# A change to a kernel

A Trainium2 kernel in Tile. Each change is traced through the code before it is run; then its result is given, and at the end why.

## The inputs

From the reference program:

~~~python
D_MODEL = 1024
BATCH = 1
SEQ = 256
DEPTH = 1
DEC_BATCH = 8
DEC_SEQ = 4
PAST_LEN = 256
PAGE_SIZE = 128
HEAD_DIM = 64
N_HEADS_SB = 8
N_HEADS_MOBA = 8
SB_WIDTH = N_HEADS_SB * HEAD_DIM
MOBA_WIDTH = N_HEADS_MOBA * HEAD_DIM
IN_WIDTH = 3 * SB_WIDTH + 3 * MOBA_WIDTH + 2 * D_MODEL
ROPE_DIM = HEAD_DIM // 4
ROPE_THETA = 500000.0
SB_Q_BLOCK = 128
MOBA_BLOCK = 256
MOBA_TOPK = 3
MOBA_Q_CHUNK = 16
N_GROUPS = 4
EXPERTS_PER_GROUP = 4
N_EXPERTS = N_GROUPS * EXPERTS_PER_GROUP
TOP_K_IN_GROUP = 2
D_EXPERT = 256
NORM_EPS = 1e-6
POOL_NUM = 5
POOL_DEN = 4
kernel_name = "stickbreak_moba_hiermoe_decode_step"
_drawn_inputs = setup_inputs
def setup_inputs(seed: int = 0) -> dict:
    key = jax.random.key(seed)
    ks = jax.random.split(key, 24)
    n_pages = PAST_LEN // PAGE_SIZE
    n_phys = (DEC_BATCH * n_pages * POOL_NUM) // POOL_DEN
    f32 = jnp.float32
    nrm = lambda k, shape, scale: jax.random.normal(k, shape, f32) * scale
    pool_shape = (DEPTH, n_phys, PAGE_SIZE, N_HEADS_SB, HEAD_DIM)
    pool_shape_m = (DEPTH, n_phys, PAGE_SIZE, N_HEADS_MOBA, HEAD_DIM)
    perm = jax.random.permutation(ks[6], n_phys)
    page_table = perm[:DEC_BATCH * n_pages].reshape(DEC_BATCH, n_pages).astype(jnp.int32)
    return {
        "x_prompt": nrm(ks[0], (BATCH, SEQ, D_MODEL), 1.0),
        "x_sample": nrm(ks[1], (DEC_BATCH, DEC_SEQ, D_MODEL), 1.0),
        "cache_sb_k": nrm(ks[2], pool_shape, 1.0),
        "cache_sb_v": nrm(ks[3], pool_shape, 1.0),
        "cache_moba_k": nrm(ks[4], pool_shape_m, 1.0),
        "cache_moba_v": nrm(ks[5], pool_shape_m, 1.0),
        "page_table": page_table,
        "g_mix": 1.0 + nrm(ks[7], (DEPTH, D_MODEL), 0.01),
        "w_in": nrm(ks[8], (DEPTH, D_MODEL, IN_WIDTH), D_MODEL ** -0.5),
        "w_proj_sb": nrm(ks[9], (DEPTH, SB_WIDTH, D_MODEL), SB_WIDTH ** -0.5),
        "w_proj_moba": nrm(ks[10], (DEPTH, MOBA_WIDTH, D_MODEL), MOBA_WIDTH ** -0.5),
        "w_out": nrm(ks[11], (DEPTH, D_MODEL, D_MODEL), D_MODEL ** -0.5),
        "g_ffn": 1.0 + nrm(ks[12], (DEPTH, D_MODEL), 0.01),
        "w_router_group": nrm(ks[13], (DEPTH, D_MODEL, N_GROUPS), D_MODEL ** -0.5),
        "b_router_group": nrm(ks[14], (DEPTH, N_GROUPS), 0.01),
        "w_router_expert": nrm(ks[15], (DEPTH, D_MODEL, N_EXPERTS), D_MODEL ** -0.5),
        "b_router_expert": nrm(ks[16], (DEPTH, N_EXPERTS), 0.01),
        "w_expert_gate": nrm(ks[17], (DEPTH, N_EXPERTS, D_MODEL, D_EXPERT), D_MODEL ** -0.5),
        "w_expert_up": nrm(ks[18], (DEPTH, N_EXPERTS, D_MODEL, D_EXPERT), D_MODEL ** -0.5),
        "w_expert_down": nrm(ks[19], (DEPTH, N_EXPERTS, D_EXPERT, D_MODEL), D_EXPERT ** -0.5),
        "g_final": 1.0 + nrm(ks[20], (D_MODEL,), 0.01),
    }
def setup_inputs(seed=0):
    import zlib
    import numpy as np
    out = dict(_drawn_inputs(seed))
    spreads = {}
    factors = {'b_router_expert': 6.313, 'g_final': 5.893}
    for name, (base, spread) in spreads.items():
        noise = np.random.default_rng([zlib.crc32(name.encode()), seed]).standard_normal(out[name].shape)
        drawn = base * np.exp(spread * noise) if base else spread * noise
        out[name] = __import__('jax').numpy.asarray(drawn.astype(out[name].dtype))
    for name, factor in factors.items():
        out[name] = (out[name] * factor).astype(out[name].dtype)
    return out
~~~

## The kernel

This version passes the check below. Parts that the changes do not touch are left out, as marked.

~~~python
from collections import deque
import numpy as np
import concourse.bass as bass
import concourse.tile as tile
from concourse import mybir
F32 = mybir.dt.float32
F32R = mybir.dt.float32r
BF16 = mybir.dt.bfloat16
I32 = mybir.dt.int32
AF = mybir.ActivationFunctionType
ALU = mybir.AluOpType
AX = mybir.AxisListType
PSUM = bass.MemoryType.PSUM
DRAM = bass.MemoryType.DRAM
D = 1024
NP_, NS = 256, 32
NT = NP_ + NS
NB, NQ = 8, 4
NH, HD = 8, 64
PAGE = 128
NPHYS = 20
NE, FE = 16, 256
CAP = 64
EPS = 1e-6
NEG = -1e30
TW = (128, 128, 32)
def const_blob():
    p = np.arange(128)
    cols = {}
    cols["ident"] = np.eye(128)
    cols["strict"] = np.where(p[None, :] < p[:, None], 0.0, NEG)
    cols["incl"] = np.where(p[None, :] <= p[:, None], 0.0, NEG)
    b, q = p // 32, p % 4
    c = np.arange(32)
    for g in range(2):
        same = (c[None, :] // 4) == (b[:, None] + 4 * g)
        cols[f"ns{g}"] = np.where(same & (c[None, :] % 4 < q[:, None]), 0.0, NEG)
        cols[f"ni{g}"] = np.where(same & (c[None, :] % 4 <= q[:, None]), 0.0, NEG)
    half = 8
    inv = np.float32(500000.0) ** (-np.arange(half, dtype=np.float32) / np.float32(half))
    for t in range(3):
        pos = (t * 128 + p if t < 2 else NP_ + p % 4).astype(np.float32)
        ang = (pos[:, None] * inv[None, :].astype(np.float32)).astype(np.float32)
        co, si = np.cos(ang), np.sin(ang)
        cols[f"rope{t}"] = np.concatenate([co, co, -si, si], axis=1)
# ... lines 46 to 58 stand in the diff
        at[k] = (off, off + v.shape[1])
        off += v.shape[1]
        parts.append(v)
# ... lines 62 to 68 stand in the diff
        self.dense = deque()
        self.streams = []
    def spawn(self, gen, delay=0.0):
        self.streams.append([self.now + delay, gen])
    def add(self, gen):
        self.dense.append(gen)
    def step_dense(self):
        while self.dense:
            try:
                self.now += next(self.dense[0])
                return True
            except StopIteration:
                self.dense.popleft()
        return False
    def run(self, drain_dense=True):
        while True:
            for st in self.streams:
                if st[0] <= self.now:
                    try:
                        cost, lat = next(st[1])
                        self.now += cost
                        st[0] = self.now + lat
                    except StopIteration:
                        self.streams.remove(st)
                    break
            else:
                if not self.streams and not drain_dense:
                    return
                if self.step_dense():
                    continue
                if not self.streams:
                    return
                self.now = min(st[0] for st in self.streams)
def build(tc, I, O):
    nc = tc.nc
    V = nc.vector
    mm = nc.tensor.matmul
    cst = tc.alloc_tile_pool(name="cst", bufs=1)
    wp = tc.alloc_tile_pool(name="wp", bufs=3)
    gx = tc.alloc_tile_pool(name="gx", bufs=1)
    at = tc.alloc_tile_pool(name="at", bufs=1)
    ps = tc.alloc_tile_pool(name="ps", bufs=4, space=PSUM)
    dr = tc.alloc_tile_pool(name="dr", bufs=1, space=DRAM)
    order = tc.manual_schedule(engines={mybir.EngineType.PE})
# ... lines 113 to 141 stand in the diff
    newmask = [[bfc[:, 384 + 64 * g + 32 * x:384 + 64 * g + 32 * x + 32] for g in range(2)] for x in range(2)]
    rst1 = cst.tile([128, 128 + NT], F32, name="rst1")
    nc.gpsimd.memset(rst1, 1.0)
    nc.gpsimd.memset(rst1[:, 127:128], 0.0)
    rst, ones = rst1[:, 0:384], rst1[:, 128:128 + NT]
# ... lines 147 to 153 stand in the diff
    def rstd_of(ss, out, n):
        nc.scalar.activation(out, ss, AF.Ln, bias=epst[:n], scale=1.0 / D)
        nc.scalar.activation(out, out, AF.Exp, scale=-0.5)
    xT = gx.tile([128, 8, NT], F32, name="xT")
    xTh = gx.tile([128, 8, NT], F32R, tag="th", name="xTh")
# ... lines 159 to 169 stand in the diff
                nc.tensor.transpose(pv[:, k, :], xsrc[t][:, (4 * kk + k) * 128:(4 * kk + k + 1) * 128], ident[:n, :n])
            ks = slice(4 * kk, 4 * kk + 4)
            nc.scalar.copy(xT[:, ks, cols], pv)
            xg = at.tile([128, 4, 128], F32, tag="KT", name=f"xg{t}_{kk}", bufs=4)
# ... lines 174 to 188 stand in the diff
        V.tensor_scalar_mul(rb8, rb, 0.125)
    raws = {}
    def raw(key, parts):
        if key not in raws:
            t = wp.tile([128, 8, 256], F32, tag="raw", name=f"raw{key}")
            for (k0, k1, src) in parts:
                nc.sync.dma_start(t[:, k0:k1, :], src)
            raws[key] = t
        return raws[key]
    def split(src, name):
        h = wp.tile([128, 8, 128], F32R, tag="wh", name=f"h{name}")
        nc.scalar.copy(h, src)
        l = wp.tile([128, 8, 128], F32R, tag="wl", name=f"l{name}")
        V.tensor_sub(l, src, h.bitcast(F32))
        return h, l
    def held(name, h, l, k0, nk, mh, ml, o):
        for k in range(k0, k0 + nk):
            mm(o, h[:, k, :], mh[:, k, :], start=(k == k0), stop=False)
            mm(o, h[:, k, :], ml[:, k, :], start=False, stop=False)
            mm(o, l[:, k, :], mh[:, k, :], start=False, stop=(k == k0 + nk - 1))
            yield 370.0
    w_in = I["w_in"].rearrange("(k p) c -> p k c", p=128)
    def g1(ct, fin):
        c = ct // 2
        r = raw(f"i{c}", [(0, 8, w_in[:, :, c * 256:(c + 1) * 256])])
        h, l = split(r[:, :, (ct % 2) * 128:(ct % 2) * 128 + 128], f"i{ct}")
        pt = P("mm", f"g{ct}")
        yield from held(f"i{ct}", h, l, 0, 8, xTh, xTl, pt[:, 0:NT])
# ... lines 217 to 220 left out
    for i in range(3):
        t = at.tile([128, 384], F32, name=f"pad{i}")
        nc.gpsimd.memset(t[:, NT:384], 0.0)
        pad.append(t)
# ... lines 225 to 232 left out
    def store(dp, ds, j, nt):
        js = slice(j * 128, (j + 1) * 128)
        nc.sync.dma_start(O[dp].rearrange("(t p) c -> p t c", p=128)[:, :, js], nt[:, 0:2, :])
        nc.sync.dma_start(O[ds][:, js], nt[0:32, 2, :])
    def done(x):
        S[x]["left"] -= 1
        if S[x]["left"] == 0:
            drv.spawn(prompt_attn(x))
            start_sample(x)
    def start_sample(x):
# ... lines 243 to 251 left out
        drv.spawn(sample_attn(x), 2000)
    def to_nat(src, name):
        pt = P("at", f"nt{name}")
        pv = pt[:, 0:384].rearrange("p (t c) -> p t c", t=3)
        for t in range(3):
            nc.tensor.transpose(pv[:, t, :], src[:, t * 128:(t + 1) * 128], ident)
        return pv
    def k_plain(x, j):
        kT = S[x]["kT"]
        pt = P("at", f"ntk{x}{j}")
        pv = pt[:, 0:384].rearrange("p (t c) -> p t c", t=3)
        for t in range(3):
            nc.tensor.transpose(pv[:TW[t], t, :], kT[:, j, t * 128:t * 128 + TW[t]], ident)
        nt = at.tile([128, 3, 128], F32, tag="nat", name=f"nk{x}{j}", bufs=4)
        nc.any.tensor_copy(nt[:, 0:2, :], pv[:, 0:2, :])
        nc.any.tensor_copy(nt[0:32, 2, :], pv[0:32, 2, :])
        store(names[x][0], names[x][2], j, nt)
        done(x)
        yield 270.0, 0.0
    def v_plain(x, j, src):
        pv = to_nat(src, f"v{x}{j}")
        vn = S[x]["vn"][:, :, j * 128:(j + 1) * 128]
        nc.any.tensor_copy(vn, pv)
        store(names[x][1], names[x][3], j, vn)
        done(x)
        yield 330.0, 0.0
    rope_t = cc("rope0")[:, 0:1]
    r0 = AT["rope0"][0]
    rope_t = blob[:, r0:r0 + 96].rearrange("p (t c) -> p t c", t=3)
    def roped(x, j, src, isq):
        pv = to_nat(src, f"r{isq}{j}")
        nt = at.tile([128, 3, 128], F32, tag="nat", name=f"nr{isq}{j}", bufs=4)
        nc.any.tensor_copy(nt, pv)
# ... lines 285 to 287 left out
        G = nc.gpsimd
        G.tensor_mul(a, v[:, :, :, 0:16], rope_t[:, :, None, 0:16].broadcast_to([128, 3, 2, 16]))
        G.tensor_mul(b[:, :, :, 0:8], v[:, :, :, 8:16], rope_t[:, :, None, 16:24].broadcast_to([128, 3, 2, 8]))
        G.tensor_mul(b[:, :, :, 8:16], v[:, :, :, 0:8], rope_t[:, :, None, 24:32].broadcast_to([128, 3, 2, 8]))
# ... lines 292 to 294 left out
        yield 330.0, 2500.0
        pt = P("at", f"rt{isq}{j}")
        for t in range(3):
            n = TW[t]
            nc.tensor.transpose(pt[:, t * 128:t * 128 + n], nt[:n, t, :], ident[:n, :n])
        if isq:
            V.tensor_scalar_mul(S[x]["qT"][:, j, :], pt[:, 0:NT], 0.125)
        else:
            nc.any.tensor_copy(S[x]["kT"][:, j, :], pt[:, 0:NT])
        done(x)
        yield 270.0, 0.0
# ... lines 306 to 337 left out
        t = at.tile([128, 384], F32, tag="t1", name=f"t1{name}", bufs=2)
# ... lines 339 to 343 left out
        V.tensor_tensor_scan(out=t[:, :w][:, ::-1], data0=resets[:, ::-1], data1=s[:, :w][:, ::-1],
                             initial=0.0, op0=ALU.mult, op1=ALU.add)
# ... lines 346 to 359 left out
    def prompt_attn(x):
# ... lines 361 to 377 left out
        for i in range(9):
# ... lines 379 to 386 left out
            wait = max(0.0, t0[h] + lat - drv.now)
            if wait:
                yield 0.0, wait
# ... lines 390 to 395 left out
            if h % 2 == 0:
                po[j] = P("po", f"po{x}{j}")
            mm(po[j][lo:lo + 64, 0:256], vn[:, 0, h * 64:(h + 1) * 64], aT[:, 0:256], start=True, stop=False)
            mm(po[j][lo:lo + 64, 128:256], vn[:, 1, h * 64:(h + 1) * 64], aT[:, 256:384], start=False, stop=True)
            if h % 2 == 1:
                nc.any.tensor_copy(oT[:, 4 * x + j, 0:256], po[j][:, 0:256])
            yield 640.0, 0.0
    def pages(src, b, name):
        t = at.tile([128, 1024], F32, tag="pg", name=name, bufs=5)
        nc.gpsimd.indirect_dma_start(out=t, out_offset=None, in_=src,
                                     in_offset=bass.IndirectOffsetOnAxis(ap=pidx[:, b:b + 1], axis=0),
                                     bounds_check=NPHYS * PAGE // 2 - 1, oob_is_err=False)
        return t.rearrange("p (c d) -> p c d", c=2)
    def sample_attn(x):
        ck, cv = (I["cache_sb_k"], I["cache_sb_v"]) if x == 0 else (I["cache_moba_k"], I["cache_moba_v"])
        kT, vn, Qb = S[x]["kT"], S[x]["vn"], S[x]["Qb"]
        for G in range(2):
            pt = P("ss", f"ss{x}{G}")
            for j in range(4):
                mm(pt[:, 256:NT], Qb[:, j, 4 * G:4 * G + 4, :, :].rearrange("p b h q -> p (b h q)"), kT[:, j, 256:NT],
                   start=(j == 0), stop=False)
            mm(pt[:, 256:NT], identb, newmask[x][G], start=False, stop=True)
            yield 500.0, 0.0
            KT = []
            for bb in range(4):
# ... lines 421 to 423 left out
                for c in range(2):
                    pk = P("at", f"pk{x}{b}{c}")
                    pv = pk.rearrange("p (j t) -> p j t", j=4)
                    for j in range(4):
                        nc.tensor.transpose(pv[:, j, :], kp[:, c, j * 128:(j + 1) * 128], ident)
                    nc.any.tensor_copy(kt[:, :, c::2], pv)
                    yield 440.0, 700.0
                KT.append(kt)
            for j in range(4):
                for bb in range(4):
                    mm(pt[32 * bb:32 * bb + 32, 0:256], Qb[:, j, 4 * G + bb, :, :].rearrange("p h q -> p (h q)"),
                       KT[bb][:, j, :], start=(j == 0), stop=(j == 3))
            yield 1900.0, 0.0
            if x == 0:
                a = soft_sb(pt[:, 0:NT], NT, ones, f"s{x}{G}")
                yield 0.0, 4500.0
            else:
                a = soft_mx(pt, [(0, NT)], f"s{x}{G}")
                yield 0.0, 3000.0
            pa = P("at", f"pas{x}{G}")
            for c in range(2):
                nc.tensor.transpose(pa[:, c * 128:(c + 1) * 128], a[:, c:256:2], ident)
            nc.tensor.transpose(pa[0:32, 256:384], a[:, 256:NT], ident)
            aT = at.tile([128, 384], F32, tag="t3", name=f"aTs{x}{G}", bufs=2)
            nc.any.tensor_copy(aT[:, 0:256], pa[:, 0:256])
            nc.any.tensor_copy(aT[0:32, 256:384], pa[0:32, 256:384])
            yield 330.0, 1200.0
            po = P("at", f"pos{x}{G}")
            mm(po, aT[0:32, 256:384], vn[0:32, 2, :], start=True, stop=False)
            vps = [pages(cv, 4 * G + bb, f"vp{x}{G}{bb}") for bb in range(4)]
            for c in range(2):
                for bb in range(4):
                    mm(po[32 * bb:32 * bb + 32, :], aT[:, c * 128 + 32 * bb:c * 128 + 32 * bb + 32], vps[bb][:, c, :],
                       start=False, stop=(c == 1))
            om = at.tile([128, 512], F32, tag="om", name=f"om{x}{G}")
            V.tensor_mul(om.rearrange("p (h d) -> p h d", d=HD), po.rearrange("p (h d) -> p h d", d=HD),
                         cc("mask8")[:, :, None].broadcast_to([128, 8, HD]))
            yield 2700.0, 1200.0
            pd = P("at", f"pd{x}{G}")
            for j in range(4):
                mm(pd[:, j * 16:(j + 1) * 16], om[:, j * 128:(j + 1) * 128], cc("sel"), start=True, stop=True)
            nc.any.tensor_copy(oT[:, 4 * x:4 * x + 4, 256 + 16 * G:272 + 16 * G],
                               pd[:, 0:64].rearrange("p (j t) -> p j t", j=4))
            yield 430.0, 0.0
# ... lines 468 to 470 left out
    drv.add(g1(4, fin_k0(0)))
    drv.step_dense()
    bcast_rstd()
    for j in range(1, 4):
        drv.add(g1(4 + j, fin_k0(j)))
    for j in range(4):
        drv.add(g1(8 + j, fin_v(0, j)))
    for j in range(4):
        drv.add(g1(j, fin_q0(j)))
    for j in range(4):
        drv.add(g1(16 + j, fin_r(1, j, 0)))
    for j in range(4):
        drv.add(g1(12 + j, fin_r(1, j, 1)))
    for j in range(4):
        drv.add(g1(20 + j, fin_v(1, j)))
    for i in range(16):
        drv.add(g1(24 + i, fin_g(i)))
    drv.run()
    at.release()
    xm = tc.alloc_tile_pool(name="xm", bufs=1, side="right")
    x2 = xm.tile([128, 3, D], F32, name="x2")
    g2b = xm.tile([128, D], F32, name="g2b")
    nc.sync.dma_start(g2b, I["g_ffn"][None, :].broadcast_to([128, D]))
# ... lines 494 to 497 left out
    for x in range(2):
        sl = slice(4 * x, 4 * x + 4)
        nc.scalar.copy(oTh[:, sl, :], oT[:, sl, :])
        V.tensor_sub(oTl[:, sl, :], oT[:, sl, :], oTh[:, sl, :].bitcast(F32))
    wps = I["w_proj_sb"].rearrange("(j p) c -> p j c", p=128)
    wpm = I["w_proj_moba"].rearrange("(j p) c -> p j c", p=128)
    mh, ml = {}, {}
    def proj(ct):
        c = ct // 2
        cs = slice(c * 256, (c + 1) * 256)
        r = raw(f"p{c}", [(0, 4, wps[:, :, cs]), (4, 8, wpm[:, :, cs])])
        h, l = split(r[:, :, (ct % 2) * 128:(ct % 2) * 128 + 128], f"p{ct}")
        for x in range(2):
            pt = P("mm", f"p{ct}{x}")
            yield from held(f"p{ct}{x}", h, l, 4 * x, 4, oTh, oTl, pt[:, 0:NT])
            V.tensor_mul(gates[8 * x + ct], pt[:, 0:NT], gates[8 * x + ct])
        V.tensor_add(gates[ct], gates[ct], gates[8 + ct])
        mh[ct] = gx.tile([128, NT], F32R, tag="g", name=f"mh{ct}", bufs=18)
# ... lines 516 to 532 stand in the diff
        h, l = split(r[:, :, (dt % 2) * 128:(dt % 2) * 128 + 128], f"o{dt}")
        pt = P("mm", f"o{dt}")
        o = pt[:, 0:NT]
        for k in range(8):
            mm(o, h[:, k, :], mh[k], start=(k == 0), stop=False)
            mm(o, h[:, k, :], ml[k], start=False, stop=False)
            mm(o, l[:, k, :], mh[k], start=False, stop=(k == 7))
            yield 370.0
        xt = xm.tile([128, NT], F32, tag="xt", name=f"xt{dt}", bufs=3)
        V.tensor_add(xt, o, xT[:, dt, :])
        drv.spawn(back(dt, xt), 900)
    def back(dt, xt):
# ... lines 545 to 551 stand in the diff
        nc.any.tensor_copy(x2[:, 0:2, ds], pb[:, 0:256].rearrange("p (t c) -> p t c", t=2))
        nc.any.tensor_copy(x2[0:32, 2, ds], pb[0:32, 256:384])
        yield 700.0, 0.0
    for ct in range(8):
        drv.add(proj(ct))
    for dt in range(8):
        drv.add(outp(dt))
    ring = tc.alloc_tile_pool(name="ring", bufs=NRING, side="right")
    drv.run()
    gx.release()
    wp.release()
# ... lines 563 to 568 stand in the diff
        nc.scalar.activation(junk, x2[:n, t, :], AF.Square, accum_out=st[:n, t, 2:3])
# ... lines 570 to 576 stand in the diff
        n = TW[t]
# ... lines 578 to 658 stand in the diff
        o = pt[:n, t * 16:(t + 1) * 16]
        for u in range(t):
            mm(o, onesb[:TW[u], :n], OHs[:TW[u], u, :], start=(u == 0), stop=False)
        mm(o, trib[:n, :n], OHs[:n, t, :], start=(t == 0), stop=True)
# ... lines 663 to 713 stand in the diff
    with tc.If(cnt > CAP):
        ov = tc.alloc_tile_pool(name="ov", bufs=1)
        nc.sync.dma_start(cw_d, cw)
        xnT = ov.tile([128, 8, NT], F32, name="xnT")
        for t in range(3):
            n = TW[t]
            xv = xns[t][:n].rearrange("t (p k) -> t k p", k=8)
            for k in range(8):
                pt = P("at", f"ox{t}{k}")
                nc.tensor.transpose(pt[:, 0:n], xv[:, k, :], ident[:n, :n])
                V.tensor_copy(xnT[:, k, t * 128:t * 128 + n], pt[:, 0:n])
        with tc.For_i(0, NE, 1) as e:
            cwe = ov.tile([128, 3], F32, name="cwe")
            nc.sync.dma_start(cwe, cw_d[:, :, bass.ds(e, 1)].rearrange("p t o -> p (t o)"))
            for fk in range(2):
                fs = slice(fk * 128, (fk + 1) * 128)
                wgt = ov.tile([128, 8, 128], F32, name=f"owg{fk}", tag="owg")
                nc.sync.dma_start(wgt, I["w_expert_gate"][bass.ds(e, 1)].rearrange("o (p k) f -> p (o k) f", k=8)[:, :, fs])
                wut = ov.tile([128, 8, 128], F32, name=f"owu{fk}", tag="owu")
                nc.sync.dma_start(wut, I["w_expert_up"][bass.ds(e, 1)].rearrange("o (p k) f -> p (o k) f", k=8)[:, :, fs])
                wdt = ov.tile([128, D], F32, name=f"owd{fk}", tag="owd")
                nc.sync.dma_start(wdt, I["w_expert_down"][bass.ds(e, 1)].rearrange("o f d -> (o f) d")[fs, :])
                for t in range(3):
                    n = TW[t]
                    pg, pu = P("mm", f"opg{fk}{t}"), P("mm", f"opu{fk}{t}")
                    for k in range(8):
                        xx = xnT[:, k, t * 128:t * 128 + n]
                        mm(pg[:n, 0:128], xx, wgt[:, k, :], start=(k == 0), stop=(k == 7))
                        mm(pu[:n, 0:128], xx, wut[:, k, :], start=(k == 0), stop=(k == 7))
                    hh = ov.tile([128, 128], F32, name=f"ohh{fk}{t}", tag="ohh")
                    nc.scalar.activation(hh[:n], pg[:n, 0:128], AF.Silu)
                    V.scalar_tensor_tensor(hh[:n], hh[:n], cwe[:n, t:t + 1], pu[:n, 0:128], op0=ALU.mult, op1=ALU.mult)
                    ph = P("at", f"oph{fk}{t}")
                    nc.tensor.transpose(ph[:, 0:n], hh[:n], ident[:n, :n])
                    hT = ov.tile([128, 128], F32, name=f"ohT{fk}{t}", tag="ohT")
                    V.tensor_copy(hT[:, 0:n], ph[:, 0:n])
                    for c in range(2):
                        pd = P("mm", f"opd{fk}{t}{c}")
                        mm(pd[:n], hT[:, 0:n], wdt[:, c * 512:(c + 1) * 512], start=True, stop=True)
                        V.tensor_add(x2[:n, t, c * 512:(c + 1) * 512], x2[:n, t, c * 512:(c + 1) * 512], pd[:n])
        ov.release()
    rp.release()
    mo = tc.alloc_tile_pool(name="mo", bufs=1)
    nslot = [0]
    def slot_tile(shape, name):
        i = nslot[0] % (NRING + NRING2)
        nslot[0] += 1
        if i < NRING:
            return ring.tile(shape, F32, tag="w", name=name)
        return ring2.tile(shape, F32, tag="w", name=name)
    W = []
    for pr in range(8):
        gu = []
        for i in range(2):
            e = 2 * pr + i
            t = slot_tile([128, 8, 512], f"gu{e}")
            nc.sync.dma_start(t[:, :, 0:256], I["w_expert_gate"][e].rearrange("(p k) f -> p k f", k=8))
            nc.sync.dma_start(t[:, :, 256:512], I["w_expert_up"][e].rearrange("(p k) f -> p k f", k=8))
            gu.append(t)
        wd = slot_tile([128, 2, 2, D], f"wd{pr}")
# ... lines 774 to 839 stand in the diff
        if t < 2:
            nc.sync.dma_start(O["y_prompt"][t * 128:(t + 1) * 128, :], yo)
        else:
            nc.sync.dma_start(O["y_sample"], yo[:32])
    order.__exit__(None, None, None)
    mo.release()
    ring2.release()
    wk.release()
    ring.release()
    xm.release()
    dr.release()
    ps.release()
    cst.release()
_IN_SHAPES = {
    "x_prompt": (NP_, D), "x_sample": (NS, D),
    "cache_sb_k": (NPHYS * PAGE // 2, 1024), "cache_sb_v": (NPHYS * PAGE // 2, 1024),
    "cache_moba_k": (NPHYS * PAGE // 2, 1024), "cache_moba_v": (NPHYS * PAGE // 2, 1024),
    "page_table": (16,), "g_mix": (D,), "w_in": (D, 5120), "w_proj_sb": (512, D), "w_proj_moba": (512, D),
    "w_out": (D, D), "g_ffn": (D,), "w_router_group": (D, 4), "b_router_group": (4,), "w_router_expert": (D, 16),
    "b_router_expert": (16,), "w_expert_gate": (NE, D, FE), "w_expert_up": (NE, D, FE), "w_expert_down": (NE, FE, D),
    "g_final": (D,),
}
_OUT_SHAPES = [
    ("y_prompt", (NP_, D), (1, NP_, D)), ("y_sample", (NS, D), (NB, NQ, D)),
# ... lines 864 to 868 left out
def kernel(**inputs):
# ... lines 870 to 872 left out
    arrays, I, O = {}, {}, {}
    for name, shape in _IN_SHAPES.items():
        arrays[f"in_{name}"] = np.ascontiguousarray(np.asarray(inputs[name]).reshape(shape))
    arrays["in_blob"] = BLOB
    for name, a in arrays.items():
        I[name[3:]] = nc.dram_tensor(name, a.shape, mybir.dt.from_np(a.dtype), kind="ExternalInput").ap()
    for name, shape, _ in _OUT_SHAPES:
        O[name] = nc.dram_tensor(f"out_{name}", shape, F32, kind="ExternalOutput").ap()
    with tile.TileContext(nc, **TC_ARGS) as tc:
        build(tc, I, O)
    r = _run(nc, [arrays], core_ids=[0]).results[0]
    return tuple(np.asarray(r[f"out_{name}"]).reshape(full) for name, _, full in _OUT_SHAPES)
~~~

## The check

Each version is built for the chip and then run in the instruction-level simulator with its race detector on. The run must end, and the outputs must be finite and agree with the reference within bounds. A version can fail by a data race, a semaphore race, a deadlock, NaN or inf, wrong values, a read of memory that it has not written, or a refusal by the build. The simulator fills memory that was never written with NaN and refuses most reads of bytes that still belong to an earlier tile. Tile gives a tile its slot at its first write; tiles of one tag take their slots in the order in which the code first writes them, while other ready work may be reordered; a deadlock over slots is found when the kernel is built.

## Change 1, to the kernel above

~~~diff
--- before.py
+++ after.py
@@ -46,13 +46,11 @@
     cols["mask8"] = (np.arange(8)[None, :] == (p[:, None] % 32) // 4)
     cols["sel"] = (np.arange(16)[None, :] == (b * 4 + q)[:, None])
     cols["tri"] = (p[:, None] < p[None, :])
-    cols["tok"] = np.stack([p, np.zeros(128), p, np.ones(128), p, 2 * np.ones(128)], axis=1)
+    cols["tok"] = np.concatenate([np.stack([p, np.full(128, t), np.ones(128)], axis=1) for t in range(3)], axis=1)
     cols["pid2"] = p[:, None] % 64
-    cols["io4"] = np.tile(np.arange(4)[None, :], (128, 1))
-    cols["io64"] = np.tile(np.arange(64)[None, :], (128, 1))
+    cols["io64"] = np.tile(1 + np.arange(64)[None, :], (128, 1))
     cols["g4"] = np.tile(np.arange(16)[None, :] // 4, (128, 1))
     cols["io16"] = np.tile(np.arange(16)[None, :], (128, 1))
-    cols["base"] = np.tile(64 * np.arange(16)[None, :], (128, 1))
     at, parts, off = {}, [], 0
     for k, v in cols.items():
         v = np.asarray(v, np.float32)
@@ -62,7 +60,7 @@
     return np.ascontiguousarray(np.concatenate(parts, axis=1)), at
 BLOB, AT = const_blob()
 TC_ARGS = {"schedule_with_timeline_sim": True}
-NRING, NRING2 = 4, 4
+NRING, NRING2 = 4, 3
 class Driver:
     def __init__(self):
         self.now = 0.0
@@ -113,29 +111,27 @@
     order.__enter__()
     nc.scalar.preload_act_table_set("natural_log_exp_and_others")
     xn_d = dr.tile([NT, D], F32, name="xn_d")
-    y_d = dr.tile([NE * CAP, D], F32, name="y_d")
     NBUF = {"mm": 2, "at": 4, "ss": 1, "po": 1}
     def P(tag, name):
         return ps.tile([128, 512], F32, tag=tag, name=name, bufs=NBUF[tag])
     drv = Driver()
-    xa = wp.tile([128, 2, D], F32, tag="raw", name="xa")
-    xb = wp.tile([128, 2, D], F32, tag="raw", name="xb")
-    xp = I["x_prompt"].rearrange("(t p) d -> p t d", p=128)
-    nc.sync.dma_start(xa[:, 0, :], xp[:, 0, :])
+    xs = [at.tile([128, D], F32, tag="pg", name=f"xs{t}", bufs=5) for t in range(3)]
     blob = cst.tile([128, BLOB.shape[1]], F32, name="blob")
-    nc.scalar.dma_start(blob, I["blob"])
-    nc.sync.dma_start(xa[:, 1, :], xp[:, 1, :])
-    nc.sync.dma_start(xb[0:32, 0, :], I["x_sample"])
     gmix = cst.tile([128, 8], F32, name="gmix")
-    nc.gpsimd.dma_start(gmix, I["g_mix"].rearrange("(k p) -> p k", p=128))
     ptb = cst.tile([128, 16], I32, name="ptb")
-    nc.gpsimd.dma_start(ptb, I["page_table"][None, :].broadcast_to([128, 16]))
+    nc.sync.dma_start(xs[0], I["x_prompt"][0:128, :])
+    nc.scalar.dma_start(blob[:, 0:128], I["blob"][:, 0:128])
+    nc.sync.dma_start(xs[1], I["x_prompt"][128:256, :])
+    nc.scalar.dma_start(gmix, I["g_mix"].rearrange("(k p) -> p k", p=128))
+    nc.sync.dma_start(xs[2][0:32], I["x_sample"])
+    nc.scalar.dma_start(ptb, I["page_table"][None, :].broadcast_to([128, 16]))
+    nc.scalar.dma_start(blob[:, 128:], I["blob"][:, 128:])
     def cc(name):
         a, b = AT[name]
         return blob[:, a:b]
     ident = cc("ident")
     bfc = cst.tile([128, 128 * 3 + 32 * 4], BF16, name="bfc")
-    V.tensor_copy(bfc, blob[:, AT["ident"][0]:AT["ni1"][1]])
+    nc.gpsimd.tensor_copy(bfc, blob[:, AT["ident"][0]:AT["ni1"][1]])
     identb = bfc[:, 0:128]
     strictb = bfc[:, 128:256]
     inclb = bfc[:, 256:384]
@@ -147,7 +143,7 @@
     pidx = cst.tile([128, NB], I32, name="pidx")
     for g in range(2):
         hs = slice(64 * g, 64 * g + 64)
-        V.tensor_scalar(pidx[hs], ptb[hs, g::2], float(PAGE // 2), cc("pid2")[hs], op0=ALU.mult, op1=ALU.add)
+        nc.gpsimd.tensor_scalar(pidx[hs], ptb[hs, g::2], float(PAGE // 2), cc("pid2")[hs], op0=ALU.mult, op1=ALU.add)
     epst = cst.tile([128, 1], F32, name="epst")
     V.memset(epst, EPS)
     st = cst.tile([128, 3, 4], F32, name="st")
@@ -159,11 +155,11 @@
     xTl = gx.tile([128, 8, NT], F32R, tag="tl", name="xTl")
     rb = cst.tile([128, NT], F32, name="rb")
     rb8 = cst.tile([128, NT], F32, name="rb8")
-    xsrc = [xa[:, 0, :], xa[:, 1, :], xb[0:32, 0, :]]
-    for t in range(3):
-        n = TW[t]
-        cols = slice(t * 128, t * 128 + n)
-        for kk in range(2):
+    xsrc = [xs[0], xs[1], xs[2][0:32]]
+    for kk in range(2):
+        for t in range(3):
+            n = TW[t]
+            cols = slice(t * 128, t * 128 + n)
             pt = P("at", f"xt{t}_{kk}")
             pv = pt[:, 0:4 * n].rearrange("p (k t) -> p k t", k=4)
             for k in range(4):
@@ -174,15 +170,16 @@
             V.tensor_mul(xg[:, :, 0:n], pv, gmix[:, ks, None].broadcast_to([128, 4, n]))
             nc.scalar.copy(xTh[:, ks, cols], xg[:, :, 0:n])
             V.tensor_sub(xTl[:, ks, cols], xg[:, :, 0:n], xTh[:, ks, cols].bitcast(F32))
+    junk = at.tile([128, D], F32, tag="pg", name="junk", bufs=5)
     for t in range(3):
         n = TW[t]
-        nc.scalar.activation(xb[:n, 1, :], xsrc[t], AF.Square, accum_out=st[:n, t, 0:1])
+        nc.scalar.activation(junk[:n], xsrc[t], AF.Square, accum_out=st[:n, t, 0:1])
         rstd_of(st[:n, t, 0:1], st[:n, t, 1:2], n)
     def bcast_rstd():
         pt = P("at", "rb")
         for t in range(3):
             n = TW[t]
-            dg = at.tile([128, 128], F32, tag="om", name=f"dg{t}")
+            dg = at.tile([128, 128], F32, tag="t1", name=f"dg{t}", bufs=2)
             V.tensor_scalar_mul(dg[:n, 0:n], ident[:n, 0:n], st[:n, t, 1:2])
             mm(pt[:, t * 128:t * 128 + n], ones[:n, 0:128], dg[:n, 0:n], start=True, stop=True)
         nc.scalar.copy(rb, pt[:, 0:NT])
@@ -516,17 +513,25 @@
         nc.scalar.copy(mh[ct], gates[ct])
         ml[ct] = gx.tile([128, NT], F32R, tag="g", name=f"ml{ct}", bufs=18)
         V.tensor_sub(ml[ct], gates[ct], mh[ct].bitcast(F32))
-    wr = xm.tile([128, 8, 20], F32, name="wr")
+    wr = xm.tile([128, 8, 24], F32, name="wr")
+    nc.gpsimd.memset(wr, 0.0)
     nc.sync.dma_start(wr[:, :, 0:4], I["w_router_group"].rearrange("(k p) c -> p k c", p=128))
-    nc.sync.dma_start(wr[:, :, 4:20], I["w_router_expert"].rearrange("(k p) c -> p k c", p=128))
+    nc.sync.dma_start(wr[:, :, 8:24], I["w_router_expert"].rearrange("(k p) c -> p k c", p=128))
     gffn = xm.tile([128, 8], F32, name="gffn")
     nc.sync.dma_start(gffn, I["g_ffn"].rearrange("(k p) -> p k", p=128))
-    V.tensor_mul(wr, wr, gffn[:, :, None].broadcast_to([128, 8, 20]))
-    br = xm.tile([128, 20], F32, name="br")
+    V.tensor_mul(wr, wr, gffn[:, :, None].broadcast_to([128, 8, 24]))
+    br = xm.tile([128, 24], F32, name="br")
+    nc.gpsimd.memset(br, NEG)
     nc.sync.dma_start(br[:, 0:4], I["b_router_group"][None, :].broadcast_to([128, 4]))
-    nc.sync.dma_start(br[:, 4:20], I["b_router_expert"][None, :].broadcast_to([128, 16]))
+    nc.sync.dma_start(br[:, 8:24], I["b_router_expert"][None, :].broadcast_to([128, 16]))
     w_out = I["w_out"].rearrange("(k p) c -> p k c", p=128)
     lgp = P("ss", "lgp")
+    trib = xm.tile([128, 128], BF16, name="trib")
+    nc.gpsimd.tensor_copy(trib, cc("tri"))
+    onesb = xm.tile([128, 128], BF16, name="onesb")
+    nc.gpsimd.memset(onesb, 1.0)
+    tokb = xm.tile([128, 3, 3], BF16, name="tokb")
+    nc.gpsimd.tensor_copy(tokb, cc("tok").rearrange("p (t c) -> p t c", c=3))
     def outp(dt):
         c = dt // 2
         r = raw(f"o{c}", [(0, 8, w_out[:, :, c * 256:(c + 1) * 256])])
@@ -545,7 +550,7 @@
         pb = P("at", f"bk{dt}")
         for t in range(3):
             n = TW[t]
-            mm(lgp[:n, t * 20:(t + 1) * 20], xt[:, t * 128:t * 128 + n], wr[:, dt, :],
+            mm(lgp[:n, t * 24:(t + 1) * 24], xt[:, t * 128:t * 128 + n], wr[:, dt, :],
                start=(dt == 0 and t == 0), stop=(dt == 7), skip_group_check=True)
             nc.tensor.transpose(pb[:n, t * 128:(t + 1) * 128], xt[:, t * 128:t * 128 + n], ident)
         ds = slice(dt * 128, (dt + 1) * 128)
@@ -563,6 +568,10 @@
     wk = tc.alloc_tile_pool(name="wk", bufs=1)
     ring2 = tc.alloc_tile_pool(name="ring2", bufs=NRING2)
     rp = tc.alloc_tile_pool(name="rp", bufs=1)
+    ioi = rp.tile([128, 384], I32, name="ioi")
+    nc.gpsimd.iota(ioi, pattern=[[1, 384]], base=0, channel_multiplier=0)
+    io384 = wk.tile([128, 384], F32, name="io384")
+    nc.gpsimd.tensor_copy(io384, ioi)
     gfb = wk.tile([128, D], F32, name="gfb")
     nc.sync.dma_start(gfb, I["g_final"][None, :].broadcast_to([128, D]))
     def sumsq(t, n, junk):
@@ -570,7 +579,7 @@
         rstd_of(st[:n, t, 2:3], st[:n, t, 3:4], n)
         return st[:n, t, 3:4]
     nc.scalar.preload_act_table_set("natural_log_exp_and_others")
-    lg = rp.tile([128, 3, 20], F32, name="lg")
+    lg = rp.tile([128, 3, 24], F32, name="lg")
     V.memset(lg, 0.0)
     xns = []
     for t in range(3):
@@ -578,81 +587,29 @@
         xn = rp.tile([128, D], F32, name=f"xn{t}")
         xns.append(xn)
         r = sumsq(t, n, xn[:n])
-        V.scalar_tensor_tensor(lg[:n, t, :], lgp[:n, t * 20:(t + 1) * 20], r, br[:n], op0=ALU.mult, op1=ALU.add)
-        V.scalar_tensor_tensor(xn[:n], x2[:n, t, :], r, g2b[:n], op0=ALU.mult, op1=ALU.mult)
-        nc.sync.dma_start(xn_d[t * 128:t * 128 + n, :], xn[:n])
-    def s3(name, *dims):
-        return rp.tile([128, 3, *dims], F32, name=name)
-    def bc(ap, *dims):
-        return ap.broadcast_to([128, 3, *dims])
-    io4 = cc("io4")
-    def first_max(val, mx, name):
-        e = s3(f"e{name}", 4)
-        V.tensor_tensor(e, val, bc(mx[:, :, None], 4), op=ALU.is_equal)
-        c = s3(f"c{name}", 4)
-        V.scalar_tensor_tensor(c, e, -100.0, io4[:, None, :].broadcast_to([128, 3, 4]), op0=ALU.mult, op1=ALU.add)
-        f = s3(f"f{name}")
-        V.tensor_reduce(f, c, axis=AX.X, op=ALU.min)
-        V.tensor_tensor(e, c, bc(f[:, :, None], 4), op=ALU.is_equal)
-        return e
-    gl = lg[:, :, 0:4]
-    gm = s3("gm")
-    V.tensor_reduce(gm, gl, axis=AX.X, op=ALU.max)
-    ge = s3("ge", 4)
-    V.tensor_tensor(ge, gl, bc(gm[:, :, None], 4), op=ALU.subtract)
-    nc.scalar.activation(ge, ge, AF.Exp)
-    gs = s3("gs")
-    V.tensor_reduce(gs, ge, axis=AX.X, op=ALU.add)
-    gp = s3("gp")
-    V.reciprocal(gp, gs)
-    gmx = s3("gmx")
-    V.tensor_reduce(gmx, ge, axis=AX.X, op=ALU.max)
-    goh = first_max(ge, gmx, "g")
-    V.tensor_mul(gp, gp, gmx)
-    el4 = s3("el4", 4, 4)
-    for t in range(3):
-        V.tensor_mul(el4[:, t], lg[:, t, 4:20].rearrange("p (g e) -> p g e", g=4),
-                     goh[:, t, :, None].broadcast_to([128, 4, 4]))
-    el = s3("el", 4)
-    V.tensor_reduce(el, el4.rearrange("p t g e -> p t e g"), axis=AX.X, op=ALU.add)
-    em = s3("em")
-    V.tensor_reduce(em, el, axis=AX.X, op=ALU.max)
-    V.tensor_tensor(el, el, bc(em[:, :, None], 4), op=ALU.subtract)
-    nc.scalar.activation(el, el, AF.Exp)
-    es = s3("es")
-    V.tensor_reduce(es, el, axis=AX.X, op=ALU.add)
-    V.reciprocal(es, es)
-    V.tensor_tensor(el, el, bc(es[:, :, None], 4), op=ALU.mult)
-    p1 = s3("p1")
-    V.tensor_reduce(p1, el, axis=AX.X, op=ALU.max)
-    oh1 = first_max(el, p1, "a")
-    e2 = s3("e2", 4)
-    V.scalar_tensor_tensor(e2, oh1, -4.0, el, op0=ALU.mult, op1=ALU.add)
-    p2 = s3("p2")
-    V.tensor_reduce(p2, e2, axis=AX.X, op=ALU.max)
-    oh2 = first_max(e2, p2, "b")
-    wsum = s3("wsum")
-    V.tensor_add(wsum, p1, p2)
-    V.reciprocal(wsum, wsum)
-    wts = wk.tile([128, 2, 3], F32, name="wts")
-    for i, pp in enumerate((p1, p2)):
-        V.tensor_mul(wts[:, i], gp, pp)
-        V.tensor_mul(wts[:, i], wts[:, i], wsum)
+        V.scalar_tensor_tensor(lg[:n, t, :], lgp[:n, t * 24:(t + 1) * 24], r, br[:n], op0=ALU.mult, op1=ALU.add)
+    def s3(name, *dims, dt=F32):
+        return rp.tile([128, 3, *dims], dt, name=name)
+    U32 = mybir.dt.uint32
+    gv, gi, gif = s3("gv", 8), s3("gi", 8, dt=U32), s3("gif")
+    for t in range(3):
+        V.max(gv[:, t, :], lg[:, t, 0:8])
+        V.max_index(gi[:, t, :], gv[:, t, :], lg[:, t, 0:8])
+    V.tensor_copy(gif, gi[:, :, 0])
+    el, ev, ei, eif = s3("el", 16), s3("ev", 8), s3("ei", 8, dt=U32), s3("eif", 2)
+    for t in range(3):
+        V.tensor_scalar(el[:, t, :], cc("g4"), gif[:, t:t + 1], NEG, op0=ALU.not_equal, op1=ALU.mult)
+    V.tensor_add(el, el, lg[:, :, 8:24])
+    for t in range(3):
+        V.max(ev[:, t, :], el[:, t, :])
+        V.max_index(ei[:, t, :], ev[:, t, :], el[:, t, :])
+    V.tensor_copy(eif, ei[:, :, 0:2])
     OH = [s3("OH0", 16), s3("OH1", 16)]
-    for i, oh in enumerate((oh1, oh2)):
-        for t in range(3):
-            V.tensor_tensor(OH[i][:, t].rearrange("p (g e) -> p g e", g=4),
-                            goh[:, t, :, None].broadcast_to([128, 4, 4]), oh[:, t, None, :].broadcast_to([128, 4, 4]),
-                            op=ALU.mult)
-    OHs = rp.tile([128, 3, 16], BF16, name="OHs")
-    V.tensor_add(OHs, OH[0], OH[1])
-    trib = rp.tile([128, 128], BF16, name="trib")
-    V.tensor_copy(trib, cc("tri"))
-    onesb = rp.tile([128, 128], BF16, name="onesb")
-    V.memset(onesb, 1.0)
-    tokb = rp.tile([128, 3, 2], BF16, name="tokb")
-    V.tensor_copy(tokb, cc("tok").rearrange("p (t c) -> p t c", c=2))
-    pos = s3("pos", 16)
+    OHs = s3("OHs", 16, dt=BF16)
+    for t in range(3):
+        V.tensor_scalar(OH[0][:, t, :], cc("io16"), eif[:, t, 0:1], None, op0=ALU.is_equal)
+    for t in range(3):
+        V.scalar_tensor_tensor(OHs[:, t, :], cc("io16"), eif[:, t, 1:2], OH[0][:, t, :], op0=ALU.is_equal, op1=ALU.add)
     pt = P("mm", "cums")
     for t in range(3):
         n = TW[t]
@@ -663,51 +620,82 @@
     o = pt[:, 48:64]
     for t in range(3):
         mm(o, onesb[:TW[t], :], OHs[:TW[t], t, :], start=(t == 0), stop=(t == 2))
-    V.memset(pos, 0.0)
-    V.tensor_copy(pos[:, 0:2, :], pt[:, 0:32].rearrange("p (t e) -> p t e", t=2))
-    V.tensor_copy(pos[:32, 2, :], pt[:32, 32:48])
+    posm = s3("posm", 16)
+    for t in range(3):
+        n = TW[t]
+        V.scalar_tensor_tensor(posm[:n, t, :], pt[:n, t * 16:(t + 1) * 16], 1.0, OHs[:n, t, :], op0=ALU.add, op1=ALU.mult)
+    BIG = 65536.0
+    onehot = [rp.tile([128, 16, CAP], BF16, name=f"oneh{t}") for t in range(3)]
+    inv = wk.tile([128, 8], I32, name="inv")
+    invf = wk.tile([128, 8], F32, name="invf")
+    i1 = rp.tile([128, 8], F32, name="i1")
+    pi = P("at", "inv")
+    piv = pi[:, 0:24].rearrange("p (r c) -> p r c", c=3)
+    for (e0, e1) in ((0, 4), (4, 16)):
+        for t in range(3):
+            n = TW[t]
+            V.tensor_tensor(onehot[t][:n, e0:e1, :], posm[:n, t, e0:e1, None].broadcast_to([n, e1 - e0, CAP]),
+                            cc("io64")[:n, None, :].broadcast_to([n, e1 - e0, CAP]), op=ALU.is_equal)
+        for pr in range(e0 // 2, e1 // 2):
+            for t in range(3):
+                n = TW[t]
+                mm(piv[:, pr, :], onehot[t][:n, 2 * pr:2 * pr + 2, :].rearrange("p e s -> p (e s)"), tokb[:n, t, :],
+                   start=(t == 0), stop=(t == 2))
+        rs = slice(e0 // 2, e1 // 2)
+        V.tensor_scalar(i1[:, rs], piv[:, rs, 1], 128.0, BIG, op0=ALU.mult, op1=ALU.add)
+        V.scalar_tensor_tensor(i1[:, rs], piv[:, rs, 2], -BIG, i1[:, rs], op0=ALU.mult, op1=ALU.add)
+        V.tensor_add(inv[:, rs], piv[:, rs, 0], i1[:, rs])
+        V.tensor_add(invf[:, rs], piv[:, rs, 0], i1[:, rs])
+        if e0 == 0:
+            for t in range(3):
+                n = TW[t]
+                V.scalar_tensor_tensor(xns[t][:n], x2[:n, t, :], st[:n, t, 3:4], g2b[:n], op0=ALU.mult, op1=ALU.mult)
+                nc.sync.dma_start(xn_d[t * 128:t * 128 + n, :], xns[t][:n])
+    def bc(ap, *dims):
+        return ap.broadcast_to([128, 3, *dims])
+    ge, gs, ee, es, w2 = s3("ge", 4), s3("gs"), s3("ee", 2), s3("es"), s3("w2", 2)
+    V.tensor_tensor(ge, lg[:, :, 0:4], bc(gv[:, :, 0:1], 4), op=ALU.subtract)
+    nc.scalar.activation(ge, ge, AF.Exp)
+    V.tensor_reduce(gs, ge, axis=AX.X, op=ALU.add)
+    V.reciprocal(gs, gs)
+    e4, s4 = s3("e4", 16), s3("s4")
+    V.tensor_tensor(e4, el, bc(ev[:, :, 0:1], 16), op=ALU.subtract)
+    nc.scalar.activation(e4, e4, AF.Exp)
+    V.tensor_reduce(s4, e4, axis=AX.X, op=ALU.add)
+    V.reciprocal(s4, s4)
+    V.tensor_tensor(ee, ev[:, :, 0:2], bc(ev[:, :, 0:1], 2), op=ALU.subtract)
+    nc.scalar.activation(ee, ee, AF.Exp)
+    V.tensor_tensor(ee, ee, bc(s4[:, :, None], 2), op=ALU.mult)
+    V.tensor_reduce(es, ee, axis=AX.X, op=ALU.add)
+    V.reciprocal(es, es)
+    V.tensor_tensor(ee, ee, bc(gs[:, :, None], 2), op=ALU.mult)
+    V.tensor_tensor(w2, ee, bc(es[:, :, None], 2), op=ALU.mult)
+    V.tensor_sub(OH[1], OHs, OH[0])
+    cw, tmp = s3("cw", 16), s3("tmp", 16)
+    V.tensor_tensor(cw, OH[0], bc(w2[:, :, 0:1], 16), op=ALU.mult)
+    V.tensor_tensor(tmp, OH[1], bc(w2[:, :, 1:2], 16), op=ALU.mult)
+    V.tensor_add(cw, cw, tmp)
+    cw3 = s3("cw3", 16, 3, dt=BF16)
+    V.tensor_copy(cw3[:, :, :, 0], cw)
+    V.tensor_sub(tmp, cw, cw3[:, :, :, 0])
+    V.tensor_copy(cw3[:, :, :, 1], tmp)
+    V.tensor_sub(cw3[:, :, :, 2], tmp, cw3[:, :, :, 1])
+    pw = P("at", "pw")
+    pwv = pw[:, 0:48].rearrange("p (r c) -> p r c", c=6)
+    for pr in range(8):
+        for t in range(3):
+            n = TW[t]
+            mm(pwv[:, pr, :], onehot[t][:n, 2 * pr:2 * pr + 2, :].rearrange("p e s -> p (e s)"),
+               cw3[:n, t, 2 * pr:2 * pr + 2, :].rearrange("p e c -> p (e c)"), start=(t == 0), stop=(t == 2))
+    wsl = wk.tile([128, 8], F32, name="wsl")
+    for i in range(2):
+        V.tensor_reduce(wsl[64 * i:64 * i + 64, :], pwv[64 * i:64 * i + 64, :, 3 * i:3 * i + 3], axis=AX.X, op=ALU.add)
     mxc = rp.tile([128, 1], F32, name="mxc")
     V.tensor_reduce(mxc, pt[:, 48:64], axis=AX.X, op=ALU.max)
     mxi = rp.tile([128, 1], I32, name="mxi")
     V.tensor_copy(mxi, mxc)
-    slot = wk.tile([128, 2, 3], I32, name="slot")
-    pb = s3("pb", 16)
     over = s3("over", 16)
-    V.tensor_scalar(over, pos, float(CAP), None, op0=ALU.is_ge)
-    V.tensor_tensor(pb, pos, cc("base")[:, None, :].broadcast_to([128, 3, 16]), op=ALU.add)
-    V.scalar_tensor_tensor(pb, over, 1.0e6, pb, op0=ALU.mult, op1=ALU.add)
-    tmp = s3("tmp", 16)
-    sl_f = rp.tile([128, 2, 3], F32, name="sl_f")
-    for i in range(2):
-        V.tensor_mul(tmp, OH[i], pb)
-        V.tensor_reduce(sl_f[:, i], tmp, axis=AX.X, op=ALU.add)
-    V.tensor_copy(slot, sl_f)
-    posm = s3("posm", 16)
-    ohf = s3("ohf", 16)
-    V.tensor_add(ohf, OH[0], OH[1])
-    V.scalar_tensor_tensor(posm, pos, 1.0, ohf, op0=ALU.add, op1=ALU.mult)
-    V.tensor_scalar_add(posm, posm, -1.0)
-    onehot = []
-    for t in range(3):
-        oh = rp.tile([128, 16, CAP], BF16, name=f"oneh{t}")
-        n = TW[t]
-        V.tensor_tensor(oh[:n], posm[:n, t, :, None].broadcast_to([n, 16, CAP]),
-                        cc("io64")[:n, None, :].broadcast_to([n, 16, CAP]), op=ALU.is_equal)
-        onehot.append(oh)
-    pt = P("mm", "inv")
-    for pr in range(8):
-        for t in range(3):
-            n = TW[t]
-            mm(pt[:, 2 * pr:2 * pr + 2], onehot[t][:n, 2 * pr:2 * pr + 2, :].rearrange("p e s -> p (e s)"), tokb[:n, t, :],
-               start=(t == 0), stop=(t == 2))
-    inv2 = rp.tile([128, 8, 2], F32, name="inv2")
-    V.tensor_copy(inv2, pt[:, 0:16].rearrange("p (r c) -> p r c", c=2))
-    inv = wk.tile([128, 8], I32, name="inv")
-    V.scalar_tensor_tensor(inv, inv2[:, :, 1], 128.0, inv2[:, :, 0], op0=ALU.mult, op1=ALU.add)
-    cw = rp.tile([128, 3, 16], F32, name="cw")
-    V.tensor_tensor(cw, OH[0], bc(wts[:, 0, :, None], 16), op=ALU.mult)
-    V.tensor_tensor(tmp, OH[1], bc(wts[:, 1, :, None], 16), op=ALU.mult)
-    V.tensor_add(cw, cw, tmp)
+    V.tensor_scalar(over, posm, float(CAP) + 0.5, None, op0=ALU.is_ge)
     V.tensor_mul(cw, cw, over)
     cw_d = dr.tile([128, 3, NE], F32, name="cw_d")
     cnt = nc.values_load(mxi[0:1, 0:1], min_val=0, max_val=NT)
@@ -774,66 +762,83 @@
         for i in range(2):
             nc.sync.dma_start(wd[:, i], I["w_expert_down"][2 * pr + i].rearrange("(p k) d -> p k d", k=2))
         W.append((gu, wd))
-    hid = {}
-    def up(pr):
-        gu = W[pr][0]
-        xe = mo.tile([128, D], F32, tag="xe", name=f"xe{pr}", bufs=2)
-        nc.gpsimd.indirect_dma_start(out=xe, out_offset=None, in_=xn_d[:, :],
+    xes = [mo.tile([128, D], F32, name=f"xe{i}") for i in range(2)]
+    for i in range(2):
+        nc.gpsimd.memset(xes[i], 0.0)
+    xeTs = {}
+    def fetch(pr):
+        nc.gpsimd.indirect_dma_start(out=xes[pr % 2], out_offset=None, in_=xn_d[:, :],
                                      in_offset=bass.IndirectOffsetOnAxis(ap=inv[:, pr:pr + 1], axis=0),
                                      bounds_check=NT - 1, oob_is_err=False)
+    def turn(pr):
         xeT = mo.tile([128, 8, 128], F32, tag="xeT", name=f"xeT{pr}", bufs=2)
-        xv = xe.rearrange("t (p k) -> t k p", k=8)
+        xv = xes[pr % 2].rearrange("t (p k) -> t k p", k=8)
         for kk in range(2):
             pt = P("at", f"xe{pr}{kk}")
             pv = pt.rearrange("p (k t) -> p k t", k=4)
             for k in range(4):
                 nc.tensor.transpose(pv[:, k, :], xv[:, 4 * kk + k, :], ident)
             nc.any.tensor_copy(xeT[:, 4 * kk:4 * kk + 4, :], pv)
+        xeTs[pr] = xeT
+    def up(pr):
+        gu = W[pr][0]
         pt = P("mm", f"gu{pr}")
         for k in range(8):
             for i in range(2):
-                mm(pt[64 * i:64 * i + 64, :], xeT[:, k, 64 * i:64 * i + 64], gu[i][:, k, :], start=(k == 0), stop=(k == 7))
+                mm(pt[64 * i:64 * i + 64, :], xeTs[pr][:, k, 64 * i:64 * i + 64], gu[i][:, k, :],
+                   start=(k == 0), stop=(k == 7))
+            if k == 3 and pr < 7:
+                if pr < 6:
+                    fetch(pr + 2)
+                turn(pr + 1)
+            yield 920.0
         h = mo.tile([128, 256], F32, tag="h", name=f"h{pr}", bufs=2)
         nc.scalar.activation(h, pt[:, 0:256], AF.Silu)
         V.tensor_mul(h, h, pt[:, 256:512])
-        hid[pr] = h
-    def down(pr):
+        drv.spawn(down(pr, h), 1500)
+    def down(pr, h):
         wd = W[pr][1]
-        h = hid[pr]
         ph = P("at", f"ph{pr}")
         hv = h.rearrange("t (p k) -> t k p", k=2)
         for k in range(2):
             nc.tensor.transpose(ph[:, k * 128:(k + 1) * 128], hv[:, k, :], ident)
         hT = mo.tile([128, 2, 128], F32, tag="hT", name=f"hT{pr}", bufs=2)
         nc.any.tensor_copy(hT, ph[:, 0:256].rearrange("p (k t) -> p k t", k=2))
-        ye = mo.tile([128, D], F32, tag="ye", name=f"ye{pr}", bufs=2)
+        PT = mo.tile([128, 384], F32R, tag="PT", name=f"PT{pr}", bufs=2)
+        V.tensor_scalar(PT, io384, invf[:, pr:pr + 1], None, op0=ALU.is_equal)
+        yield 220.0, 700.0
+        ys = []
         for c in range(2):
             pd = P("at", f"pd{pr}{c}")
             for k in range(2):
                 for i in range(2):
                     mm(pd[64 * i:64 * i + 64, :], hT[:, k, 64 * i:64 * i + 64], wd[:, i, k, c * 512:(c + 1) * 512],
                        start=(k == 0), stop=(k == 1))
-            nc.any.tensor_copy(ye[:, c * 512:(c + 1) * 512], pd)
-        nc.sync.dma_start(y_d[pr * 128:(pr + 1) * 128, :], ye)
-    up(0)
-    for pr in range(1, 8):
-        up(pr)
-        down(pr - 1)
-    down(7)
+            yh = mo.tile([128, 512], F32R, tag="yh", name=f"yh{pr}{c}", bufs=4)
+            nc.scalar.activation(yh, pd, AF.Copy, scale=wsl[:, pr:pr + 1])
+            yl = mo.tile([128, 512], F32R, tag="yl", name=f"yl{pr}{c}", bufs=4)
+            V.scalar_tensor_tensor(yl, pd, wsl[:, pr:pr + 1], yh.bitcast(F32), op0=ALU.mult, op1=ALU.subtract)
+            ys.append((yh, yl))
+            yield 1850.0, 0.0
+        yield 0.0, 1200.0
+        for t in range(3):
+            n = TW[t]
+            for c in range(2):
+                pq = P("at", f"pq{pr}{t}{c}")
+                mm(pq, PT[:, t * 128:(t + 1) * 128], ys[c][0], start=True, stop=False)
+                mm(pq, PT[:, t * 128:(t + 1) * 128], ys[c][1], start=False, stop=True)
+                cs = slice(c * 512, (c + 1) * 512)
+                V.tensor_add(x2[:n, t, cs], x2[:n, t, cs], pq[:n])
+                yield 430.0, 300.0
+    fetch(0)
+    fetch(1)
+    turn(0)
+    for pr in range(8):
+        drv.add(up(pr))
+    drv.run()
     nc.scalar.preload_act_table_set("natural_log_exp_and_others")
-    gs_ = {}
-    for t in range(3):
-        for i in range(2):
-            gs_[t, i] = mo.tile([128, D], F32, tag=("xe", "xeT", "ye")[t], name=f"gath{t}{i}", bufs=2)
-            V.memset(gs_[t, i][:TW[t]], 0.0)
     for t in range(3):
         n = TW[t]
-        for i in range(2):
-            g = gs_[t, i]
-            nc.gpsimd.indirect_dma_start(out=g[:n], out_offset=None, in_=y_d[:, :],
-                                         in_offset=bass.IndirectOffsetOnAxis(ap=slot[:n, i, t:t + 1], axis=0),
-                                         bounds_check=NE * CAP - 1, oob_is_err=False)
-            V.scalar_tensor_tensor(x2[:n, t, :], g[:n], wts[:n, i, t:t + 1], x2[:n, t, :], op0=ALU.mult, op1=ALU.add)
         yo = mo.tile([128, D], F32, tag="yo", name=f"yo{t}", bufs=2)
         r = sumsq(t, n, yo[:n])
         V.scalar_tensor_tensor(yo[:n], x2[:n, t, :], r, gfb[:n], op0=ALU.mult, op1=ALU.mult)
~~~

### Trace

1. Hunks in order.
- a. Blob: `tok` becomes (p, t, 1) per tile, `io64` runs 1..64, `io4` and `base` go.
- b. `NRING2` 4 to 3.
- c. `y_d` goes; `xs[0..2]` join tag `pg` (bufs=5); `blob` loads in two DMAs; `gmix`, `ptb` move to the scalar queue; `bfc` copy moves to GpSimd.
- d. `pidx` moves to GpSimd.
- e. `kk` outside `t`; `junk` on `pg`; `dg` on `t1` (bufs=2).
- f. `wr`, `br`, `lgp`, `lg` widen 20 to 24; `trib`, `onesb`, `tokb` move to `xm`.
- g. New `ioi`, `io384`.
- h. Router by `V.max`/`V.max_index`; new `invf`, `cw3`, `wsl`; `posm`, `onehot`, `inv` are built anew; `over` comes from `posm`.
- i. Experts: `xes`, `fetch`, `turn`, `PT`, `yh`, `yl`, `pq`; the final gathers go.

2. Tag `pg`: three `xs` and `junk` take 4 of 5 slots. All their readers precede attention, so `pages` tiles get the slots back. `junk[:n]` is only written.

3. GpSimd moves: `bfc` and `pidx` have SBUF operands only, and `pidx[hs]`, `ptb[hs]`, `pid2[hs]` share a start partition, 0 or 64. Values reach at most 19·64+63 = 1279, exact in fp32. The Trainium skill does not say whether GpSimd accepts int32 in and out with a pointer scalar. `ident` is columns 0:128, the first blob DMA.

4. `dg0..2` on two slots: `dg2` needs the matmul on `dg0`, which is earlier in PE order. No cycle forms.

5. Router padding: `wr` columns 4:8 are 0 and `br` columns 4:8 are NEG, so those logits are −1e30 and never win. `lgp` spans 72 columns of one bank, `start` only at dt=0, t=0, with disjoint columns per t. Top-2 on masked logits orders as the softmax does; `e4` of masked entries is exp(−1e30) = 0. `w2` = gs·p_i/(p1+p2) with gs = 1/Σexp, the top group's probability. The weights match the old ones.

6. Rows 32:128 of t=2 in the router: `V.memset(lg, 0.0)` covers them. All logits tie at 0; the Trainium skill does not say which indices ties give. `gi`, `el`, `ev`, `OH[0]`, `OHs` are written on all 128 rows, with finite values for an index in 0..3. Matmuls read `OHs[:n]` only.

7. `posm`: who writes it? The only writer is `V.scalar_tensor_tensor(posm[:n, t, :], pt[:n, t * 16:(t + 1) * 16], 1.0, OHs[:n, t, :], ...)`. Trips: t=0 writes rows 0:128, t=1 rows 0:128, t=2 rows 0:32. The old code had `V.memset(pos, 0.0)` before the partial copies and built `posm` full-width from `pos`; both lines are removed. `posm[32:128, 2, :]`, 96 rows × 64 bytes, has no writer.

8. Readers of `posm`. The `onehot` compare reads `posm[:n, t, e0:e1, None]`, inside the written rows. The second reader is `V.tensor_scalar(over, posm, float(CAP) + 0.5, None, op0=ALU.is_ge)`, which takes the whole tile, [128, 3, 16]. It stands outside `tc.If`, so it runs on every schedule, and it covers `posm[32:128, 2, :]`.

9. What those bytes hold. `rp` is allocated after `at.release()`, `gx.release()` and `wp.release()`, on the default side those pools used. Below it lie `wk` (`gfb` 4 KiB, `io384` 1.5 KiB, small tiles) and `ring2`, 3 × 16 KiB, about 54 KiB above `cst`. `wp` alone took 3×8 + 3×4 + 3×4 = 48 KiB, and `gx` at least 27 KiB for `xT`, `xTh`, `xTl` plus 18 × 1152 bytes of tag `g`, about 47 KiB. `rp` holds 12 KiB of `xn`, 6 KiB of `onehot` and small tiles, so it spans about 54 to 77 KiB, inside the old `gx` range, written on all 128 partitions. The bytes still belong to an earlier tile and the read is refused. Exact addresses are not printed. Were the bytes fresh NaN, `is_ge` would give 0 or 1, and only `cw[32:, 2]` would be touched, which the overflow branch uses as `cwe[:n, t:t + 1]`; the read itself remains a read of unwritten memory.

10. `inv` matmuls: `piv[:, pr, :]` is 3 fp32 columns in one bank, each pr a closed group of three with `start=(t == 0)`. The Trainium skill page "PSUM — Partial Sum Buffer" states that a first matmul clears written-bits over the bank but leaves data, so finished groups survive. A filled slot gives p + 128·t + 65536 − 65536; an empty one gives 65536, beyond `bounds_check=NT - 1`, and is skipped. `posm` of a token at rank r is r+1, matching `io64` = 1..64. `tokb` values up to 127 are exact in bf16. Each of the three instructions has one PSUM input.

11. PSUM tags: `cums` holds one `mm` slot until `mxc`; `inv` and `pw` take 2 of 4 `at` slots. `pwv` uses 48 columns; half i reads columns 3i:3i+3, the weights of expert 2pr+i, on rows 64i:64i+64. `cw3` is built before `cw` is multiplied by `over`, so `wsl` is untouched by step 8.

12. `xn` move: `xns[t][:n]` is rewritten at e0 == 0 from `st[:n, t, 3:4]`, then stored to `xn_d`, ahead of `tc.If` and of every `fetch`. All 288 rows of `xn_d` are written.

13. `xes` rotation: `fetch(0)`, `fetch(1)`, `turn(0)`; in `up(0)` `fetch(2)` overwrites `xes[0]` after `turn(0)`, then `turn(1)` reads `xes[1]`; in `up(5)` `fetch(7)` fills `xes[1]` after `turn(5)`; `up(6)` runs `turn(7)`. Skipped rows keep zeros or older finite tokens, and their `wsl` is 0 and `PT` row all zero, since 65536 matches none of 0..383.

14. Weight ring: 7 slots, three tiles per pair, 24 tiles. Tile 7 (gu3) reuses the tag slot of tile 0 (gu0), free after `up(0)`. Tile 9 (gu6, for `up(3)`) needs tile 2 (`wd0`), read in `down(0)`, spawned 1500 after `up(0)` and so issued within `up(1)` and `up(2)`. Tile 12 (gu8, `up(4)`) needs `wd1`, likewise three pairs earlier. PE order allows each release.

15. `pq`: `PT` [128, 384] is fully written, `pq` is 128 × 512, one bank, and the add reads `pq[:n]` with one PSUM input. float32r operands written by ScalarE and VectorE follow the form of `split`; the Trainium skill does not say whether a compare may write float32r. `mo` totals about 8+8+2+2+3+16+8 = 47 KiB, against 42 KiB before and 16 KiB freed from `ring2`.

16. Weighing. No printed line shows a certain build refusal, and no slot cycle was found; `iota`, `max_index` and the GpSimd `tensor_scalar` stay open as builder questions. The certain fault is the full-tile read of `posm` in the `over` line, whose rows 32:128 at t=2 lost their writer with `V.memset(pos, 0.0)`. It is met on every schedule, before the expert loop. The forecast is a refused read of bytes not written under that tile.

Verdict before the run: it reads memory that it has not written, or goes out of bounds (chance of passing: 10 in 100).

### Result

The version read memory that it had not written, or went out of bounds.

~~~text
RuntimeError: Attempt to read data for sbuf tensor posm_3399 (id: 391) accessed memory that's potentially conflicting with
  - oTl_2658 (line 494, 
~~~

## Trying a fix

Steps 7 to 9 of the trace found this fault: `posm_3399` (id 391) is the tile that `over` reads whole, and `oTl_2658` (line 494, where the message is cut) is the earlier owner of its bytes. A repair can supply rows 32:128 at t=2; a memset supplies them.

~~~diff
--- before.py
+++ after.py
@@ -622,4 +622,5 @@
         mm(o, onesb[:TW[t], :], OHs[:TW[t], t, :], start=(t == 0), stop=(t == 2))
     posm = s3("posm", 16)
+    V.memset(posm, 0.0)
     for t in range(3):
         n = TW[t]
~~~

The memset is the first write of `posm` and covers all 128 partitions, so the read in the `over` line finds zeros in the 96 spare rows and `over` is 0 there. The three partial writes follow it on the same tile. No space or slot is added. The remaining risk is a second fault that this read hid, in the `xes` rotation, the float32r scatter or the new PSUM uses of the expert loop; no printed line shows one. Chance of passing: 82 in 100.

The patched version passed the check.

The pass confirms that the full-width read in the `over` line was the fault and that `V.memset(posm, 0.0)` supplies the missing rows; the patched version was not run on a chip. The patch cures the read, gives up no part of the change, and adds one VectorE instruction. The accepted forecast risks, such as the `xes` rotation, brought no failure. No other printed tile needs the same mend.

## Why change 1 failed

The rule is the simulator's, stated in the check: most reads of bytes that still belong to an earlier tile, this one among them, are refused. The run shows that writing some rows of a tile does not hand over the rest. Before the change `over` was computed from `pos`, also full-width, and `V.memset(pos, 0.0)` covered its spare rows.

By the code, only the checker objects (not run on a chip). The stale rows reach `over`, `cw` and `cw_d` at rows 32:128 of t=2 alone; `cw3` is built before the multiply by `over`, and the overflow branch computes with `cwe[:n, t:t + 1]`, so no output depends on them.

The trace in hindsight. Steps 7 and 8 decided it. Step 14 is false in "Tile 7 (gu3)": tile 7 is `gu5`, since each pair takes three tiles. Its other reuses hold: tile 12 goes to `ring2`, whose three slots hold tiles 4, 5, 6 at first, and takes the slot of tile 5, `wd1`. Step 10 is false in "the three instructions": four read `piv`, each with one PSUM input. Step 15 is false in "42 KiB before": the old tags `xe`, `xeT`, `h`, `hT`, `ye`, `yo` take 8+8+2+2+8+8 = 36 KiB. Step 9 rested on unprinted addresses and guessed the `gx` range; the message names `oTl`, whose allocation is left out. The patched version keeps `iota`, `max_index`, the GpSimd `tensor_scalar` and the float32r compare, so the builder accepts them.

To carry over. When a rewrite drops a `memset` and fills a tile by `[:n]` slices with a short last tile, list every reader of that tile and check whether any takes rows or columns that no remaining write covers, as a full-width read does.
